# PSUM re-partitioning for the attention phase: score tiles as single banks, row maxima kept in PSUM, PSUM pools opened and closed per phase

A Trainium2 kernel in Tile, reviewed for correctness before it was run.

## The reference

~~~python
import math
import jax, jax.numpy as jnp
from jax import lax
import numpy as np
D_MODEL = 1024
BATCH = 1
SEQ = 1024
DEPTH = 2
N_EVEN = (DEPTH + 1) // 2
N_ODD = DEPTH // 2
RMS_EPS = 1e-6
LN_EPS = 1e-5
W_A = D_MODEL
CONV_K = 31
A_GROUPS = 8
H_B = 4
DQK_B = D_MODEL // (2 * H_B)
DV_B = D_MODEL // H_B
W_B = H_B * DV_B
CHUNK = 64
H_C = 8
QK_NOPE = 128
QK_ROPE = 64
V_HEAD = 128
Q_LORA = 3 * D_MODEL // 8
KV_LORA = D_MODEL // 4
W_C = H_C * V_HEAD
Q_BLOCK = 128
ROPE_THETA = 10000.0
D_GROUPS = 4
D_GROUP_CH = D_MODEL // 8
W_D = D_GROUPS * D_GROUP_CH
EVEN_SIZES = (W_A, W_A, W_A, H_B * DQK_B, H_B * DQK_B, W_B, W_B, W_B, 4 * H_B)
ODD_SIZES = (Q_LORA, KV_LORA, QK_ROPE, W_D, W_C, W_D)
P_EVEN = sum(EVEN_SIZES)
P_ODD = sum(ODD_SIZES)
kernel_name = "hybrid_conv_mlstm_mla_fnet_encoder"
def split_cols(p, sizes):
    idx = [int(i) for i in np.cumsum(sizes)[:-1]]
    return jnp.split(p, idx, axis=-1)
def rms_norm(x, g):
    xf = x.astype(jnp.float32)
    y = xf * lax.rsqrt(jnp.mean(xf * xf, axis=-1, keepdims=True) + RMS_EPS)
    return (y * g.astype(jnp.float32)).astype(x.dtype)
def group_layer_norm(x, g, b, groups):
    B, S, C = x.shape
    xf = x.astype(jnp.float32).reshape(B, S, groups, C // groups)
    mu = jnp.mean(xf, axis=-1, keepdims=True)
    xc = xf - mu
    var = jnp.mean(xc * xc, axis=-1, keepdims=True)
    y = (xc * lax.rsqrt(var + LN_EPS)).reshape(B, S, C)
    return (y * g.astype(jnp.float32) + b.astype(jnp.float32)).astype(x.dtype)
def depthwise_conv_centred(x, w, b):
    K = w.shape[0]
    y = lax.conv_general_dilated(
        x, w[:, None, :].astype(x.dtype), window_strides=(1,),
        padding=[(K // 2, K // 2)], dimension_numbers=("NWC", "WIO", "NWC"),
        feature_group_count=x.shape[-1])
    return y + b.astype(x.dtype)
def rope_tables(positions):
    inv = ROPE_THETA ** (-jnp.arange(0, QK_ROPE, 2, dtype=jnp.float32) / QK_ROPE)
    ang = positions.astype(jnp.float32)[..., None] * inv
    return jnp.cos(ang), jnp.sin(ang)
def apply_rope(x, cos, sin):
    half = x.shape[-1] // 2
    xf = x.astype(jnp.float32)
    x1, x2 = xf[..., :half], xf[..., half:]
    return jnp.concatenate([x1 * cos - x2 * sin, x1 * sin + x2 * cos], axis=-1).astype(x.dtype)
def mlstm_chunkwise(q, k, v, i_pre, f_pre):
    B, H, S, dk = q.shape
    dv = v.shape[-1]
    nc = S // CHUNK
    f32 = jnp.float32
    def chunks(a):
        return jnp.moveaxis(a.reshape(B, H, nc, CHUNK, *a.shape[3:]), 2, 0)
    qc = chunks(q.astype(f32))
    kc = chunks(k.astype(f32) * (dk ** -0.5))
    vc = chunks(v.astype(f32))
    ic = chunks(i_pre.astype(f32))
    bc = jnp.cumsum(chunks(jax.nn.log_sigmoid(f_pre.astype(f32))), axis=-1)
    tril = jnp.tril(jnp.ones((CHUNK, CHUNK), dtype=bool))
    def step(carry, inp):
        C, n, m = carry
        qb, kb, vb, ib, bb = inp
        D = jnp.where(tril, bb[..., :, None] - bb[..., None, :] + ib[..., None, :], -jnp.inf)
        a = bb + m[..., None]
        m_t = jnp.maximum(a, jnp.max(D, axis=-1))
        Dw = jnp.exp(D - m_t[..., None])
        aw = jnp.exp(a - m_t)
        s = jnp.einsum('bhtd,bhsd->bhts', qb, kb) * Dw
        num = jnp.einsum('bhts,bhsv->bhtv', s, vb) + aw[..., None] * jnp.einsum('bhtd,bhdv->bhtv', qb, C)
        den = jnp.sum(s, axis=-1) + aw * jnp.einsum('bhtd,bhd->bht', qb, n)
        h = num / jnp.maximum(jnp.abs(den), jnp.exp(-m_t))[..., None]
        bL = bb[..., -1]
        g = bL[..., None] - bb + ib
        m_new = jnp.maximum(bL + m, jnp.max(g, axis=-1))
        wk = jnp.exp(g - m_new[..., None])
        decay = jnp.exp(bL + m - m_new)
        C_new = decay[..., None, None] * C + jnp.einsum('bhs,bhsd,bhsv->bhdv', wk, kb, vb)
        n_new = decay[..., None] * n + jnp.einsum('bhs,bhsd->bhd', wk, kb)
        return (C_new, n_new, m_new), h
    init = (jnp.zeros((B, H, dk, dv), f32), jnp.zeros((B, H, dk), f32), jnp.zeros((B, H), f32))
    _, hs = lax.scan(step, init, (qc, kc, vc, ic, bc))
    return jnp.moveaxis(hs, 0, 2).reshape(B, H, S, dv)
def even_layer(x, g_pre, g_post, w_in, b_gate, conv_w, conv_b, gn_g, gn_b, hn_g, w_out):
    B, S, _ = x.shape
    h = rms_norm(x, g_pre)
    p = h @ w_in
    a_val, a_gate, z_a, q, k, v, o, z_b, gates = split_cols(p, EVEN_SIZES)
    u = a_val * jax.nn.sigmoid(a_gate)
    u = depthwise_conv_centred(u, conv_w, conv_b)
    u = jax.nn.silu(group_layer_norm(u, gn_g, gn_b, A_GROUPS))
    y_a = u * jax.nn.silu(z_a)
    to_heads = lambda t, d: t.reshape(B, S, H_B, d).transpose(0, 2, 1, 3)
    qh, kh, vh = to_heads(q, DQK_B), to_heads(k, DQK_B), to_heads(v, DV_B)
    gt = (gates.astype(jnp.float32) + b_gate.astype(jnp.float32)).reshape(B, S, 4, H_B).transpose(2, 0, 3, 1)
    i_f, f_f, i_b, f_b = gt[0], gt[1], gt[2], gt[3]
    h_fwd = mlstm_chunkwise(qh, kh, vh, i_f, f_f)
    fl = lambda t: jnp.flip(t, axis=2)
    h_bwd = fl(mlstm_chunkwise(fl(qh), fl(kh), fl(vh), fl(i_b), fl(f_b)))
    hm = (h_fwd + h_bwd).transpose(0, 2, 1, 3)
    hm = rms_norm(hm, hn_g.reshape(H_B, DV_B)).astype(x.dtype)
    hm = jax.nn.sigmoid(o.reshape(B, S, H_B, DV_B)) * hm
    y_b = hm.reshape(B, S, W_B) * jax.nn.silu(z_b)
    y = jnp.concatenate([y_a, y_b], axis=-1) @ w_out
    return x + rms_norm(y, g_post)
def odd_layer(x, cos, sin, g_pre, g_post, w_in, g_q, w_uq, g_kv, w_ukv, w_fd, w_out):
    B, S, _ = x.shape
    h = rms_norm(x, g_pre)
    p = h @ w_in
    c_q, c_kv, k_r, f_in, z_c, z_d = split_cols(p, ODD_SIZES)
    qh = (rms_norm(c_q, g_q) @ w_uq).reshape(B, S, H_C, QK_NOPE + QK_ROPE)
    q_nope = qh[..., :QK_NOPE]
    q_rope = apply_rope(qh[..., QK_NOPE:], cos[:, :, None, :], sin[:, :, None, :])
    kv = (rms_norm(c_kv, g_kv) @ w_ukv).reshape(B, S, H_C, QK_NOPE + V_HEAD)
    k_nope, v = kv[..., :QK_NOPE], kv[..., QK_NOPE:]
    k_rope = apply_rope(k_r, cos, sin)
    scale = (QK_NOPE + QK_ROPE) ** -0.5
    nb = S // Q_BLOCK
    blk = lambda t: jnp.moveaxis(t.reshape(B, nb, Q_BLOCK, *t.shape[2:]), 1, 0)
    def attend(qs):
        qn, qr = qs
        s = jnp.einsum('bqhd,bkhd->bhqk', qn, k_nope) + jnp.einsum('bqhr,bkr->bhqk', qr, k_rope)
        pr = jax.nn.softmax(s.astype(jnp.float32) * scale, axis=-1).astype(v.dtype)
        return jnp.einsum('bhqk,bkhd->bqhd', pr, v)
    att = lax.map(attend, (blk(q_nope), blk(q_rope)))
    att = jnp.moveaxis(att, 0, 1).reshape(B, S, W_C)
    y_c = att * jax.nn.silu(z_c)
    fg = f_in.astype(jnp.float32).reshape(B, S, D_GROUPS, D_GROUP_CH)
    fr = jnp.real(jnp.fft.fft2(fg, axes=(1, 3), norm="ortho")).astype(x.dtype).reshape(B, S, W_D)
    y_d = (fr @ w_fd) * jax.nn.silu(z_d)
    y = jnp.concatenate([y_c, y_d], axis=-1) @ w_out
    return x + rms_norm(y, g_post)
def setup_inputs(seed: int = 0) -> dict:
    key = jax.random.key(seed)
    ks = jax.random.split(key, 24)
    f32 = jnp.float32
    nrm = lambda k, shape, fan_in: jax.random.normal(k, shape, f32) * (fan_in ** -0.5)
    gain = lambda k, shape: 1.0 + 0.05 * jax.random.normal(k, shape, f32)
    small = lambda k, shape: 0.02 * jax.random.normal(k, shape, f32)
    x = jax.random.normal(ks[0], (BATCH, SEQ, D_MODEL), f32)
    positions = (jnp.arange(SEQ, dtype=jnp.int32)[None, :]
                 + jax.random.randint(ks[1], (BATCH, 1), 0, 1024, dtype=jnp.int32))
    fbias = jnp.linspace(3.0, 6.0, H_B, dtype=f32)
    gate_base = jnp.concatenate([jnp.zeros((H_B,), f32), fbias, jnp.zeros((H_B,), f32), fbias])
    even_b_gate = gate_base[None, :] + 0.1 * jax.random.normal(ks[2], (N_EVEN, 4 * H_B), f32)
    return {
        "x": x,
        "positions": positions,
        "even_g_pre": gain(ks[3], (N_EVEN, D_MODEL)),
        "even_g_post": gain(ks[4], (N_EVEN, D_MODEL)),
        "even_w_in": nrm(ks[5], (N_EVEN, D_MODEL, P_EVEN), D_MODEL),
        "even_b_gate": even_b_gate,
        "even_conv_w": nrm(ks[6], (N_EVEN, CONV_K, W_A), CONV_K),
        "even_conv_b": small(ks[7], (N_EVEN, W_A)),
        "even_gn_g": gain(ks[8], (N_EVEN, W_A)),
        "even_gn_b": small(ks[9], (N_EVEN, W_A)),
        "even_hn_g": gain(ks[10], (N_EVEN, W_B)),
        "even_w_out": nrm(ks[11], (N_EVEN, W_A + W_B, D_MODEL), W_A + W_B),
        "odd_g_pre": gain(ks[12], (N_ODD, D_MODEL)),
        "odd_g_post": gain(ks[13], (N_ODD, D_MODEL)),
        "odd_w_in": nrm(ks[14], (N_ODD, D_MODEL, P_ODD), D_MODEL),
        "odd_g_q": gain(ks[15], (N_ODD, Q_LORA)),
        "odd_w_uq": nrm(ks[16], (N_ODD, Q_LORA, H_C * (QK_NOPE + QK_ROPE)), Q_LORA),
        "odd_g_kv": gain(ks[17], (N_ODD, KV_LORA)),
        "odd_w_ukv": nrm(ks[18], (N_ODD, KV_LORA, H_C * (QK_NOPE + V_HEAD)), KV_LORA),
        "odd_w_fd": nrm(ks[19], (N_ODD, W_D, W_D), W_D),
        "odd_w_out": nrm(ks[20], (N_ODD, W_C + W_D, D_MODEL), W_C + W_D),
    }
def reference(x, positions, even_g_pre, even_g_post, even_w_in, even_b_gate, even_conv_w,
              even_conv_b, even_gn_g, even_gn_b, even_hn_g, even_w_out, odd_g_pre, odd_g_post,
              odd_w_in, odd_g_q, odd_w_uq, odd_g_kv, odd_w_ukv, odd_w_fd, odd_w_out):
    cos, sin = rope_tables(positions)
    h = x
    for layer in range(DEPTH):
        j = layer // 2
        if layer % 2 == 0:
            h = even_layer(h, even_g_pre[j], even_g_post[j], even_w_in[j], even_b_gate[j],
                           even_conv_w[j], even_conv_b[j], even_gn_g[j], even_gn_b[j],
                           even_hn_g[j], even_w_out[j])
        else:
            h = odd_layer(h, cos, sin, odd_g_pre[j], odd_g_post[j], odd_w_in[j], odd_g_q[j],
                          odd_w_uq[j], odd_g_kv[j], odd_w_ukv[j], odd_w_fd[j], odd_w_out[j])
    return h
_drawn_inputs = setup_inputs
def setup_inputs(seed=0):
    import zlib
    import numpy as np
    out = dict(_drawn_inputs(seed))
    spreads = {}
    factors = {'even_gn_b': 4.39, 'odd_g_q': 8.0, 'odd_g_kv': 7.344}
    for name, (base, spread) in spreads.items():
        noise = np.random.default_rng([zlib.crc32(name.encode()), seed]).standard_normal(out[name].shape)
        drawn = base * np.exp(spread * noise) if base else spread * noise
        out[name] = __import__('jax').numpy.asarray(drawn.astype(out[name].dtype))
    for name, factor in factors.items():
        out[name] = (out[name] * factor).astype(out[name].dtype)
    return out
~~~

## The kernel before

This version passed the check below.

Parts that the change does not touch are left out, as marked.

~~~python
import math
from contextlib import ExitStack
import concourse.bass as bass
import concourse.tile as tile
from concourse import mybir
from concourse._compat import with_exitstack
F32 = mybir.dt.float32
F32R = mybir.dt.float32r
I32 = mybir.dt.int32
BF16 = mybir.dt.bfloat16
AF = mybir.ActivationFunctionType
ALU = mybir.AluOpType
AX = mybir.AxisListType
P = 128
S = 1024
D = 1024
NT = S // P
NK = D // P
H = 4
DQK = 128
DV = 256
G = 8
TAPS = 31
PADL = TAPS // 2
HC = 8
RMS_EPS = 1e-6
LN_EPS = 1e-5
NEG = -(2.0 ** 100)
SB = 3
ST_BUFS = 9
E_BUFS = 3
ES_BUFS = 1
EH_BUFS = 2
PTS = [6]*7+[2]
CSP = [752]*8
EB = 3
CB = 6
OFFS = 12
FE = 4
HB = 4
SBF = 4
PN = 2
GN = 3
LN = 2
FPAD = 1080
LPRI = 200
FN = 8
RN = 99
# ... lines 49 to 51 left out
SPRI = 300
NE = 5
PAIRS = (8,9,10,6,7,5,0,1,2,3,4)
ORD = (1,2,3,-1,-2,4,-3,-4)
SEQ = "A1 Z0 C0 A2 C1 K0 A3 Z2 C2 A4 C3 O0 A5 Z4 C4 A6 C5 K1 A7 Z6 C6 C7 O1 K2 O2 O3".split()
TS = 'VVVV'
MP = 'VP'
ESP = 'PPPP'
ETP = 'PPPPPPP'
MAGIC = 0x5F3759DF
RINT = 12582912.0
C_GPRE0, C_CONVB, C_GNG, C_GNB, C_HNG = 0, 8, 16, 24, 32
C_GPRE1, C_GQ, C_GKV = 40, 48, 51
N_COLS = 53
K_ID, K_INV, N_CST = 0, 128, 160
K_TRIF, K_TRIB, K_LAST, K_FIRST, K_ONE, K_MF, K_MB, K_SEL = 0, 128, 256, 384, 512, 640, 768, 896
N_CG = 920
FI = 0
LO = ('v_v_v___', '__u__u__')
CT = 344
ST0 = 'VUTSGK'
E_CE, E_CO, E_SE, E_SO, N_DFT = 0, 258, 514, 770, 1026
@with_exitstack
def hybrid_encoder(ctx: ExitStack, tc: tile.TileContext, d):
    nc = tc.nc
    V, A, PL, T = nc.vector, nc.scalar, nc.gpsimd, nc.tensor
    PSUM = bass.MemoryType.PSUM
    DRAM = bass.MemoryType.DRAM
    def f(ap):
        return ap.bitcast(F32)
    const = ctx.enter_context(tc.tile_pool(name="const", bufs=1))
    small = ctx.enter_context(tc.tile_pool(name="small", bufs=3))
    wr_pool = ctx.enter_context(tc.tile_pool(name="wrp", reuse_waits="tile", bufs=2))
    right, tail = ctx.enter_context(ExitStack()), ctx.enter_context(ExitStack())
    wpool = right.enter_context(tc.tile_pool(name="wpool", bufs=3, side="right"))
    pages_ = ExitStack()
    pages = pages_.enter_context(tc.tile_pool(name="pages", bufs=8, side="right"))
    conv_ = ExitStack()
    cvp = conv_.enter_context(tc.tile_pool(name="cvp", reuse_waits="tile", bufs=2, side="right"))
    psc = ctx.enter_context(tc.tile_pool(name="psc", bufs=1, space=PSUM))
    ps0_ = ExitStack()
    ps0 = ps0_.enter_context(tc.tile_pool(name="ps0", bufs=7, space=PSUM))
    w_cols = 1024
    dram = ctx.enter_context(tc.tile_pool(name="dram", bufs=1, space=DRAM))
# ... lines 96 to 99 left out
    def mm_tile():
        return psm.tile([P, 1024], F32, tag="mm", name=nm("mm"))
    ring = [0]
    w_act = [True]
    def a_tile():
# ... lines 105 to 107 left out
        return psa.tile([P, 512], F32, tag="a", bufs=2, name=nm("a"))
    def d_tile():
        return psa.tile([P, 512], F32, tag="d", bufs=1, name=nm("d"))
    def c_tile():
        return psc.tile([P, 512], F32, tag="c", bufs=1, name=nm("c"))
    def bank():
        return ps0.tile([P, 512], F32, tag="s", bufs=7, name=nm("s"))
    def page(i, dt=F32R):
        return pages.tile([P, 512], dt, tag=f"pg{i}", name=nm("pg"))
    cst = const.tile([P, N_CST], F32, name="cst")
    nc.sync.dma_start(out=cst, in_=d["cst"])
    cols = const.tile([P, N_COLS], F32, name="cols")
    nc.sync.dma_start(out=cols, in_=d["cols"])
    ident = cst[:, K_ID:K_ID + P]
    def rsqrt(v, n, tg="rs"):
        vh = small.tile([P, 16], F32, tag=tg + "v", name=nm("rsv"))[:, :n]
        y = small.tile([P, 16], F32, tag=tg + "y", name=nm("rsy"))[:, :n]
        t = small.tile([P, 16], F32, tag=tg + "t", name=nm("rst"))[:, :n]
# ... lines 126 to 135 left out
    def rms_scale(ss, n, width):
        v = small.tile([P, 16], F32, tag="rsin", name=nm("rsin"))[:, :n]
# ... lines 138 to 140 left out
    def wload(src, n, bufs=None, pool=None, tags=("wh", "wl")):
        raw = wr_pool.tile([P, w_cols], F32, tag="wr", name=nm("wr"))[:, :n]
        pool = pool or wpool
        m = w_cols if tags[0] == "wh" else n
        hi = pool.tile([P, m], F32R, tag=tags[0], bufs=bufs, name=nm("wh"))[:, :n]
        lo = pool.tile([P, m], F32R, tag=tags[1], bufs=bufs, name=nm("wl"))[:, :n]
# ... lines 147 to 153 left out
    def wload0(src):
        raw = wr_pool.tile([P, 1024], F32, tag="wr", name=nm("wr"))
        hi = wpool.tile([P, 1024], F32R, tag="wh", name=nm("wh"))
        lo = wpool.tile([P, 1024], F32R, tag="wl", name=nm("wl"))
# ... lines 158 to 161 left out
        return hi, lo
    def mm3(out, lh, ll, rh, rl, start, stop, shared=False):
        T.matmul(out, lh, rh, start=start, stop=False, skip_group_check=shared)
        T.matmul(out, lh, rl, start=False, stop=False, skip_group_check=shared)
        T.matmul(out, ll, rh, start=False, stop=stop, skip_group_check=shared)
    def split_act_dve(hi, lo, src):
        A.activation(hi, src, AF.Copy)
        V.tensor_tensor(out=lo, in0=src, in1=f(hi), op=ALU.subtract)
# ... lines 170 to 172 left out
    def split_act_pool(hi, lo, src):
        A.activation(hi, src, AF.Copy)
        PL.tensor_tensor(out=lo, in0=src, in1=f(hi), op=ALU.subtract)
    def cm_unit(w, nk, xh, xl):
        hi, lo = w
        ps = mm_tile()
# ... lines 179 to 186 left out
    def prenorm_half(xt, gcol, xh, xl, half):
        xn = []
        for j in range(4):
            junk = work.tile([P, 1024], BF16, tag="S", bufs=4, name=nm("junk"))
            ss = small.tile([P, 1], F32, tag="ss", name=nm("ss"))
# ... lines 192 to 210 left out
    def x_acc():
        return [psa.tile([P, 512], F32, tag="a", bufs=2, name=nm("x")) for _ in range(2)] + [c_tile(), d_tile()]
    def op_tools(wname, n, y_ring, y_src):
        def w_src(c, kk):
            return d[wname][(c * 2 * n + kk) * P:(c * 2 * n + kk + 1) * P, :]
        def w_load(c, kk):
            t = wr_pool.tile([P, 1024], F32, tag="wr", name=nm("wr"))
            nc.sync.dma_start(out=t, in_=w_src(c, kk))
            return t
        def w_split(raw):
            hi = wpool.tile([P, 1024], F32R, tag="wh", name=nm("wh"))
            lo = wpool.tile([P, 1024], F32R, tag="wl", name=nm("wl"))
# ... lines 223 to 232 left out
        def y_split(raw):
            hi, lo = y_ring("yh"), y_ring("yl")
            split_act_dve(hi, lo, raw)
            return hi, lo
        def prod(acc, i, w, y):
            for r in range(2):
                ws = slice(r * 512, (r + 1) * 512)
                for j in range(4):
                    ts_ = slice(j * P, (j + 1) * P)
                    mm3(acc[j], y[r][0][:, ts_], y[r][1][:, ts_], w[0][:, ws], w[1][:, ws],
                        i + r == 0, i == n - 1 and r == 1)
        def block(w_raw, y_raw, acc, i):
            w = w_split(w_raw)
            prod(acc, i, w, [y_split(t) for t in y_raw])
# ... lines 247 to 256 left out
    def op_half(ysb, ss, xr):
        s1 = small.tile([P, 4], F32, tag="oss1", name=nm("oss1"))
# ... lines 259 to 263 left out
    ydp = [[dram.tile([P, 2, 512], F32, name=f"yd0_{k}_{i}") for i in range(2)] for k in range(8)]
    yd0 = [[ydp[k // 2][i][:, k % 2, :] for i in range(2)] for k in range(16)]
    x1d = [dram.tile([P, D], F32, name=f"x1d_{t}") for t in range(NT)]
    xt_all = d["x"]
    vd, kqd, fod = ([[dram.tile([P, 1024], F32, name=f"{n_}_{h}_{i}") for i in range(2)] for h in range(H)]
                    for n_ in ("vd", "kqd", "fod"))
    zad = [[dram.tile([P, 512], F32, name=f"zad_{g}_{i}") for i in range(2)] for g in range(G)]
    rowsd = [dram.tile([48, 512], F32, name=f"rowsd_{i}") for i in range(2)]
    l0 = ExitStack()
    l0a = l0.enter_context(tc.tile_pool(name="l0a", reuse_waits="tile", bufs=1))
    xb = [[(page(q), page(q)) for _ in range(4)] for q in range(4)]
    xh, xl = ([[xb[2 * half + k // 4][k % 4][i] for half in range(2)] for k in range(NK)] for i in range(2))
    rsx = l0a.tile([P, NT], F32, name="rsx")
    rsh = l0a.tile([P, NT], F32, name="rsh")
    ones2 = l0a.tile([P, 2], F32R, name="ones2")
    V.memset(f(ones2), 1.0)
    colA, colW, colD, colQ, colF = (l0a.tile([P, NT, 8], F32, name=f"col{n_}") for n_ in "AWDQF")
    gnq = l0a.tile([P, 24], F32, name="gnq")
# ... lines 282 to 285 left out
    rawp = ph1.enter_context(tc.tile_pool(name="rawp", reuse_waits="tile", bufs=4))
    rsb = rawp.tile([P, S], F32, name="rsb", bufs=1)
    gates = rawp.tile([P, NT, 16], F32, name="gates", bufs=1)
    bgate = rawp.tile([P, 16], F32, name="bgate", bufs=1)
    cwh = rawp.tile([P, G, TAPS], F32, name="cwh", bufs=1)
    def raw_tile(dt=F32):
        return rawp.tile([P, 1024], dt, tag="raw", bufs=4, name=nm("raw"))
    work = ExitStack()
    xp = work.enter_context(tc.tile_pool(name="l0x", reuse_waits="tile", bufs=4))
    raw = [[xp.tile([P, 512], F32, tag="xin", bufs=16, name=nm("xin")) for _ in range(NK)] for _ in range(2)]
# ... lines 296 to 302 left out
    def wv_load(i, m, split, hi, lo):
        r = wr_pool.tile([P, 1024], F32, tag="wr", name=nm("wr"))[:, :m * 272]
# ... lines 305 to 309 left out
    def first_load(q):
        if q == "u":
            fu_w.append(wload(d["wa"][len(fu_w) * P:(len(fu_w) + 1) * P, :], 1024))
        elif q == "v":
            i = len(wv)
            wv.append(wv_load(i, 3, split_act_dve, raw_tile(F32R), raw_tile(F32R)) if i < 2 else
                      wv_load(2, 2, split_act_pool, wpool.tile([P, 1024], F32R, tag="wh", name=nm("wh")),
                              wpool.tile([P, 1024], F32R, tag="wl", name=nm("wl"))))
# ... lines 318 to 323 left out
    for half in range(2):
        hs_ = slice(half * 512, (half + 1) * 512)
        acc = xp.tile([P, 512], F32, tag="xacc", bufs=2, name=nm("xacc"))
        A.activation(acc, raw[half][0], AF.Square)
        for k in range(1, NK):
            sq = xp.tile([P, 512], F32, tag="xsq", bufs=3, name=nm("xsq"))
            A.activation(sq, raw[half][k], AF.Square)
            (PL if half == 0 else V).tensor_tensor(out=acc, in0=acc, in1=sq, op=ALU.add)
        ah_ = xp.tile([P, 512], F32R, tag="xah", bufs=2, name=nm("xah"))
        al_ = xp.tile([P, 512], F32R, tag="xal", bufs=2, name=nm("xal"))
# ... lines 334 to 340 left out
        ssum = small.tile([P, 4], F32, tag="oss1", name=nm("xss"))
# ... lines 342 to 350 left out
    def acc_tile(shape=(P, 1024), dt=F32):
        return cvp.tile(list(shape), dt, tag="acc", bufs=2, name=nm("acc"))
    def half_tile(tag, shape=(P, 512), dt=F32):
        return cvp.tile(list(shape), dt, tag=tag, bufs=1, name=nm(tag))
    def ct_tile(shape=(P, CT), dt=F32):
        return cvp.tile(list(shape), dt, tag="ct", bufs=2, name=nm("ct"))
    def v_gates():
        n = 272
        for tt in range(NT):
            if tt % 4 == 0:
                v0 = wr_pool.tile([P, 1024], F32, tag="wr", name=nm("wr"))
# ... lines 362 to 371 left out
    def gate_prep():
# ... lines 373 to 401 left out
        rr = [cvp.tile([36, S], F32, tag="u", bufs=2, name=nm("rr")), acc_tile((36, S))]
# ... lines 403 to 465 left out
    def u_tile():
        u = cvp.tile([P, S + TAPS - 1], F32, tag="u", bufs=2, name=nm("u"))
        PL.memset(u[:, 0:PADL], 0.0)
        PL.memset(u[:, PADL + S:], 0.0)
        return u, u[:, PADL:PADL + S]
    def u_gate(uc, ps, hs_):
        V.tensor_tensor(out=uc[:, hs_], in0=ps, in1=rsb[:, hs_], op=ALU.mult)
        A.activation(uc[:, hs_], uc[:, hs_], AF.Tanh)
    def u_value(uc, ps, hs_):
        V.scalar_tensor_tensor(out=uc[:, hs_], in0=uc[:, hs_], scalar=1.0, in1=ps, op0=ALU.add, op1=ALU.mult)
        PL.tensor_tensor(out=uc[:, hs_], in0=uc[:, hs_], in1=rsb[:, hs_], op=ALU.mult)
# ... lines 477 to 496 left out
    def kq_last():
        w = [wload(d["whd"][whd_row(H - 1, 1) + kk * P:whd_row(H - 1, 1) + (kk + 1) * P, :], 1024) for kk in range(2)]
        for pr in range(4):
            ps, js2 = bank(), slice((pr % 2) * 512, (pr % 2 + 1) * 512)
            if pr % 2 == 0:
                t = wr_pool.tile([P, 1024], F32, tag="wr", name=nm("wr"))
# ... lines 503 to 527 left out
    def conv_finish(g, acc):
        st = small.tile([P, 8, 6], F32, tag="bns", name=nm("bns"))
        mv = small.tile([P, 8, 2], F32, tag="bnm", name=nm("bnm"))
# ... lines 531 to 538 left out
        v = small.tile([P, 16], F32, tag="bnv", name=nm("bnv"))
# ... lines 540 to 569 left out
    sp = ph1.enter_context(tc.tile_pool(name="sp0", reuse_waits="tile", bufs=4))
# ... lines 571 to 574 left out
    for k in range(4):
# ... lines 576 to 584 left out
        for lst, tg, src, split in ((s2, "s2", r11, split_act_pool), (s1, "s1", r22, split_act_dve),
                                    (s3, "s3", r21, split_act_dve), (s4, "s4", r12, split_act_pool)):
            lst.append(halves(sp.tile([P, 1024], F32R, tag=tg, bufs=4, name=nm(tg))))
# ... lines 588 to 592 left out
    def u_split(src, e, n=1024):
        hi = wpool.tile([P, 1024], F32R, tag="wh", name=nm("wh"))
        lo = wpool.tile([P, 1024], F32R, tag="wl", name=nm("wl"))
        (split_act_pool if e == "P" else split_act_dve)(hi[:, 0:n], lo[:, 0:n], src[:, 0:n])
        return hi, lo
    def eng(i):
        return PL if TS[i] == "P" else V
    def u_prod(o, w, c, xs, first=False):
        for k in range(4):
            ks = slice(c * 512 + k * P, c * 512 + (k + 1) * P)
            mm3(o, w[0][:, ks], w[1][:, ks], *xs[k], first and k == 0, k == 3, True)
    def t_prod(o, w, xs, first=False):
        for s in range(2):
            for j in range(2):
# ... lines 607 to 611 left out
    def pair_a(row_u, row_v, out):
# ... lines 613 to 615 left out
        t = wr_pool.tile([P, 1024], F32, tag="wr", name=nm("wr"))
# ... lines 617 to 645 left out
    def pair_t(row_u, row_v, out, scaled):
        b11 = wr_pool.tile([P, 1024], F32, tag="wr", name=nm("wr"))
# ... lines 648 to 675 left out
        t2 = wr_pool.tile([P, 1024], F32, tag="wr", name=nm("wr"))
# ... lines 677 to 749 left out
    def even_v():
        return [cvp.tile([P, S + TAPS - 1], F32, tag="u", bufs=2, name=nm("v"))[:, 0:4 * (DV + 1)].rearrange(
# ... lines 752 to 762 left out
    def l0_consts():
# ... lines 764 to 766 left out
        t = wr_pool.tile([P, 1024], F32, tag="wr", name=nm("wr"))
# ... lines 768 to 793 left out
    ps0 = ps0_.enter_context(tc.tile_pool(name="ps1", bufs=2, space=PSUM))
    l0c = l0.enter_context(tc.tile_pool(name="l0c", reuse_waits="tile", bufs=1))
    l0w = ExitStack()
    work = l0w.enter_context(tc.tile_pool(name="l0", reuse_waits="tile", bufs=2))
    def kv_load(h):
# ... lines 799 to 801 left out
        v = even_v() if h % 2 == 0 else [work.tile([P, 4, DV + 1], F32, tag="vh", bufs=2, name=nm("v")) for _ in range(2)]
# ... lines 803 to 808 left out
    def a_tile():
        return ps0.tile([P, 512], F32, tag="o", bufs=2, name=nm("o"))
    def b_tile():
        return ps0.tile([P, 512], F32, tag="b", bufs=2, name=nm("b"))
    def p_tile():
        return ps0.tile([P, 512], F32, tag="p", bufs=1, name=nm("p"))
    def row_bcast(ps, q, half, stop):
        rs_ = slice(64 * half, 64 * half + 48)
        T.matmul(ps, selr[rs_, q:q + 1].broadcast_to([48, P]), rows[rs_, :], start=True, stop=stop)
    def mlstm(h):
# ... lines 819 to 821 left out
        for i in range(2):
# ... lines 823 to 836 left out
            sb = work.tile([P, 512], F32, tag="S", bufs=SBF, name=nm("S"))
            A.activation(sb, ps, AF.Copy, scale=DQK ** -0.5)
            ss_.append(sb)
        hs = [work.tile([P, 4, DV], F32, tag="h", bufs=HB, name=nm("h")) for _ in range(2)]
        sq = small.tile([P, 8], F32, tag="hsq", name=nm("hsq"))
        state = [{}, {}]
        def prep(dd, q, i):
# ... lines 844 to 855 left out
            kw = l0c.tile([P, 2, 512], F32, tag=("kq", "vh")[dd], bufs=2, name=nm("kw"))
# ... lines 857 to 861 left out
        def step(dd, n):
# ... lines 863 to 873 left out
            if n < NT - 1:
# ... lines 875 to 877 left out
                C = work.tile([P, DV + 1], F32, tag="C", bufs=CB, name=nm("C"))
# ... lines 879 to 884 left out
            r = small.tile([P, 2], F32, tag="hr", name=nm("hr"))
# ... lines 886 to 891 left out
            else:
                V.scalar_tensor_tensor(out=hs[i][:, j, :], in0=o[:, 0:DV], scalar=r[:, 1:2],
                                       in1=hs[i][:, j, :], op0=ALU.mult, op1=ALU.add)
                jk = work.tile([P, DV], BF16, tag="hj", bufs=2, name=nm("hj"))
# ... lines 896 to 909 left out
    def fo_tiles():
        return [l0c.tile([P, 4, DV], F32, tag="fo", bufs=2, name=nm("fo")) for _ in range(2)]
# ... lines 912 to 941 left out
    def l0_tile(tag, bufs, shape=(P, 1024), dt=F32, pool=None):
        return (pool or work).tile(list(shape), dt, tag=tag, bufs=bufs, name=nm("t" + tag))
    accd = [dram.tile([P, 2, 512], F32, name=f"accd_{j}") for j in range(4)]
# ... lines 945 to 958 left out
    def early(q, t, s):
        i = (s - t) % n
        if s == 0:
            accs[q] = [ps0.tile([P, 512], F32, tag="m", bufs=2, name=nm("m")) for _ in range(2)]
# ... lines 963 to 974 left out
        for r in range(2):
            for j in range(2):
                js = slice(j * P, (j + 1) * P)
                mm3(accs[q][j], hi[:, r, js], lo[:, r, js], *w[r], s + r == 0, s == n - 1 and r == 1)
        if s == n - 1:
            for j in range(2):
# ... lines 981 to 1004 left out
    while left:
        fill()
    ps0_.close()
    conv_.close()
    xrp = l0w.enter_context(tc.tile_pool(name="xrp", reuse_waits="tile", bufs=4, side="right"))
    psm = ctx.enter_context(tc.tile_pool(name="psm", bufs=2, space=PSUM))
    psa = ctx.enter_context(tc.tile_pool(name="psa", bufs=2, space=PSUM))
    def a_tile():
        ring[0] += 1
        if ring[0] % 3 == 0:
            return d_tile()
        return psa.tile([P, 512], F32, tag="a", bufs=2, name=nm("a"))
    acc0, acc1 = op_acc(0), x_acc()
# ... lines 1018 to 1049 left out
    ss1, ss2 = (small.tile([P, 8], F32, tag="oss", name=nm("oss")) for _ in range(2))
# ... lines 1051 to 1074 left out
    def x1_rows(half, ysb, ss, xr, junk):
# ... lines 1076 to 1078 left out
        s1 = small.tile([P, 4], F32, tag="oss1", name=nm("ss"))
# ... lines 1080 to 1115 left out
    yd1 = [dram.tile([P, S], F32, name=f"yd1_{k}") for k in range(12)]
    ud = [dram.tile([P, S], F32, name=f"ud_{k}") for k in range(22)]
    p1d = [dram.tile([P, 512], F32, name=f"p1d_{k}") for k in range(NE)]
    l0d = l0.enter_context(tc.tile_pool(name="l0d", reuse_waits="tile", bufs=1))
    work = ExitStack()
    sp = work.enter_context(tc.tile_pool(name="sp", reuse_waits="tile", bufs=4))
    def s_tile(tag, dt=F32R, bufs=4):
        return sp.tile([P, 1024], dt, tag=tag, bufs=bufs, name=nm(tag))
    def c_tiles(tag, bufs=2):
        return (l0d if tag == "rsb" else l0c).tile([P, 1024], F32, tag=tag, bufs=bufs, name=nm("t" + tag))
# ... lines 1126 to 1135 left out
    def p_tile():
        pring[0] += 1
        i = pring[0] % 6
        if i in (2, 5):
            return psm.tile([P, 512], F32, tag="mm", name=nm("p"))
        return (d_tile, c_tile)[i % 3]() if i < 2 else psa.tile([P, 512], F32, tag="a", bufs=2, name=nm("p"))
    def e_tile():
        pring[0] += 1
        return c_tile() if pring[0] % 3 == 0 else psm.tile([P, 512], F32, tag="mm", name=nm("p"))
# ... lines 1145 to 1150 left out
    def u_split(src, n=1024, split=split_act_pool):
        hi = wpool.tile([P, 1024], F32R, tag="wh", name=nm("wh"))
        lo = wpool.tile([P, 1024], F32R, tag="wl", name=nm("wl"))
        split(hi[:, 0:n], lo[:, 0:n], src[:, 0:n])
        return hi, lo
    def u_raw(u, tag=None):
        t = c_tiles(tag) if tag else wr_pool.tile([P, 1024], F32, tag="wr", name=nm("wr"))
# ... lines 1158 to 1160 left out
    gd = [[dram.tile([P, 512], F32, name=f"gd_{q}_{k}") for k in range(4)] for q in range(2)]
# ... lines 1162 to 1168 left out
    def g_part(kk):
        if kk == 0:
            t = s_tile("s2")
            raw = wr_pool.tile([P, w_cols], F32, tag="wr", name=nm("wr"))[:, :256]
# ... lines 1173 to 1191 left out
    with tc.high_priority(offset=SPRI):
        x1_rows(1, ysb2, ss2, xr, lambda: sp.tile([P, 1024], BF16, tag="r", bufs=2, name=nm("junk")))
# ... lines 1194 to 1208 left out
    one = l0c.tile([P, 1], F32, name="one1")
    V.memset(one, 1.0)
    sqc = l0c.tile([P, 2 * NT], F32, name="sqc")
# ... lines 1212 to 1283 left out
    csd = dram.tile([P, 512], F32, name="csd")
    def rope_tables():
        pi = small.tile([P, 16], I32, tag="rsv", name="pi")[:, 0:NT]
        nc.sync.dma_start(out=pi, in_=d["pos"])
        pf = small.tile([P, 16], F32, tag="rsy", name="pf")[:, 0:NT]
        V.tensor_copy(pf, pi)
        cs = l0c.tile([P, 2, NT, 32], F32, tag="rows", name="cs")
# ... lines 1291 to 1316 left out
    def latent_scale():
        latent_sums()
        rqk = small.tile([P, 16], F32, tag="sqk", name="rqk")
# ... lines 1320 to 1379 left out
    keep = l1.enter_context(tc.tile_pool(name="l1keep", reuse_waits="tile", bufs=1))
    cqh = [[keep.tile([P, 512], F32R, name=f"cqh_{k}_{i}") for i in range(2)] for k in range(3)]
    cql = [[keep.tile([P, 512], F32R, name=f"cql_{k}_{i}") for i in range(2)] for k in range(3)]
    ckh = [[keep.tile([P, 512], F32R, name=f"ckh_{k}_{i}") for i in range(2)] for k in range(2)]
    ckl = [[keep.tile([P, 512], F32R, name=f"ckl_{k}_{i}") for i in range(2)] for k in range(2)]
    krh = keep.tile([P, S], F32R, name="krh")
    krl = keep.tile([P, S], F32R, name="krl")
    l1b = ExitStack()
    wb = l1b.enter_context(tc.tile_pool(name="l1b", reuse_waits="tile", bufs=1))
    def latents():
        for half in range(2):
            hs_ = slice(half * 512, (half + 1) * 512)
            for (u0, hi, lo) in ((16, [t[half] for t in cqh], [t[half] for t in cql]),
                                 (19, [t[half] for t in ckh], [t[half] for t in ckl]),
                                 (21, [krh[:, hs_]], [krl[:, hs_]])):
                for k in range(len(hi)):
                    t = wb.tile([P, 512], F32, tag="uc", bufs=6, name=nm("uc"))
                    nc.sync.dma_start(out=t, in_=ud[u0 + k][:, hs_])
                    split_act_dve(hi[k], lo[k], t)
    with tc.tile_pool(name="fn", reuse_waits="tile", bufs=1) as fn:
        a0 = [fn.tile([P, 512], F32R, name=f"a0_{i}") for i in range(8)]
        alt = fn.tile([1, 258], F32R, name="alt")
        ar = fn.tile([1, 258], F32, name="ar")
        mh = fn.tile([1, 512], F32R, name="mh")
        ml = fn.tile([1, 512], F32R, name="ml")
        def pair(pool, tag, bufs):
            return [pool.tile([P, 512], F32R, tag=tag, bufs=bufs, name=nm(tag)) for _ in range(2)]
        def part(src, *place):
            t = fn.tile([P, 512], F32, tag="fl", bufs=4, name=nm("fl"))
# ... lines 1409 to 1416 left out
        for q in range(4):
            if q == 2:
                pages_.close()
                fn2 = fm.enter_context(tc.tile_pool(name="fn2", reuse_waits="tile", bufs=1))
                gs[1].extend(part(gd[1][k], fn2, "fa", 16) for k in range(4))
                latents()
                dfth = fn2.tile([P, 2, N_DFT], F32R, name="dfth")
                dftl = fn2.tile([P, 2, N_DFT], F32R, name="dftl")
                yv = fn2.tile([P, S], F32, name="yv")
                pr = [fn2.tile([P, 258], F32, name=f"pr{i}") for i in range(2)]
                for st in range(2):
                    for c0, c1 in ((0, 514), (514, N_DFT)):
                        raw = wr_pool.tile([P, 1024], F32, tag="wr", name=nm("dr"))[:, 0:c1 - c0]
# ... lines 1430 to 1449 left out
            if q == 0:
                pt = a_tile()
                for k in range(4):
                    mm3(pt[0:1, :], fe[1][k][0][:, 0:1], fe[1][k][1][:, 0:1], *g_[k], k == 0, k == 3)
                split_act_dve(mh, ml, pt[0:1, :])
        for nt in range(4):
            ns = slice(nt * P, (nt + 1) * P)
            zt = [fn.tile([P, 512], F32, tag="fl", bufs=4, name=nm("zt")) for _ in range(2)]
            for i in range(2):
                nc.sync.dma_start(out=zt[i], in_=ud[8 + nt][:, i * 512:(i + 1) * 512])
            for q, (c0, n) in enumerate(((E_CE, 258), (E_CO, 256), (E_SE, 256), (E_SO, 256))):
                pt = a_tile()
                for st in range(2):
                    mm3(pt[:, 0:n], ah[q][st][:, ns], al[q][st][:, ns],
                        dfth[:, st, c0:c0 + n], dftl[:, st, c0:c0 + n], st == 0, st == 1 and q > 0)
                if q == 0:
                    T.matmul(pt[:, 0:n], mh[:, ns], alt, start=False, stop=False)
                    T.matmul(pt[:, 0:n], ml[:, ns], alt, start=False, stop=True)
                if q == 0 or q == 1:
                    A.activation(pr[q][:, 0:n], pt[:, 0:n], AF.Copy)
# ... lines 1470 to 1476 left out
            for i in range(2):
                hs_ = slice(i * 512, (i + 1) * 512)
                V.scalar_tensor_tensor(out=zt[i], in0=zt[i], scalar=0.5, in1=yv[:, hs_], op0=ALU.mult, op1=ALU.mult)
                nc.scalar.dma_start(out=yd1[8 + nt][:, hs_], in_=zt[i])
        fm.close()
    l1b.close()
    def a_tile():
        return psa.tile([P, 512], F32, tag="a", bufs=2, name=nm("a"))
    atl = ExitStack()
    al_ = atl.enter_context(tc.tile_pool(name="atl", reuse_waits="tile", bufs=2))
    csT = al_.tile([P, 2, NT, 32], F32, tag="kh0", bufs=1, name="csT")
    nc.sync.dma_start(out=csT.rearrange("p a t c -> p (a t c)"), in_=csd)
    cosT, sinT = csT[:, 0], csT[:, 1]
    def q_rope(g, w):
        if g == 0:
            qr = al_.tile([P, NT, 4, 64], F32, tag="qr", bufs=1, name=nm("qr"))
        for t in range(0, NT, 2):
            if g == 1 and t % 4 == 0:
                qr = al_.tile([P, 4, 4, 64], F32, tag="ql", name=nm("qr"))
            pt = a_tile()
            for j in range(2):
                for k in range(3):
                    ws = slice(k * 256, (k + 1) * 256)
                    mm3(pt[:, j * 256:(j + 1) * 256], tt_slices(cqh[k], t + j), tt_slices(cql[k], t + j),
                        w[0][:, ws], w[1][:, ws], k == 0, k == 2)
            pv = pt.rearrange("p (t h c) -> p t h c", t=2, h=8)
            m = []
            for tab in (cosT, sinT):
                m.append(al_.tile([P, 2, 8, 32], F32, tag="qrt", name=nm("rot")))
                V.tensor_tensor(out=m[-1], in0=pv, in1=tab[:, t:t + 2, None, :].broadcast_to([P, 2, 8, 32]),
                                op=ALU.mult)
            t_ = t if g == 0 else t % 4
# ... lines 1509 to 1517 left out
    qrd = dram.tile([P, NT * 256], F32, name="qrd")
# ... lines 1519 to 1522 left out
    def v_page(h, q):
# ... lines 1524 to 1526 left out
        w, vh, vl = wv[pr]
        pt = a_tile()
        for j in range(2):
            tt = 2 * q + j
            for k in range(2):
                mm3(pt[:, j * 256:(j + 1) * 256], tt_slices(ckh[k], tt), tt_slices(ckl[k], tt),
                    w[0][:, k * 256:(k + 1) * 256], w[1][:, k * 256:(k + 1) * 256], k == 0, k == 1)
        vh.append(at.tile([P, 512], F32R, tag="vh", bufs=4, name=nm("vh")))
        vl.append(at.tile([P, 512], F32R, tag="vl", bufs=4, name=nm("vl")))
        split_act_dve(vh[q], vl[q], pt)
    def load_w(h, *parts):
        for i in parts:
# ... lines 1539 to 1541 left out
    def prep_q(h):
        s_ = hd[h]
        th = al_.tile([P, S], F32R, tag="qh", name=nm("qh"))
        tl = al_.tile([P, S], F32R, tag="ql", name=nm("ql"))
        split_act_dve(th, tl, cm_unit(s_["w0"], 3, cqh, cql))
        s_["q"] = (th, tl)
    def prep_k(h, i):
        s_ = hd[h]
        hi, lo = s_["w1"]
        pt = a_tile()
        for k in range(2):
            ks = slice(k * P, (k + 1) * P)
            mm3(pt, hi[:, ks], lo[:, ks], ckh[k][i], ckl[k][i], k == 0, k == 1)
        th = al_.tile([P, 512], F32R, tag=f"kh{i}", bufs=1, name=nm("kh"))
        tl = al_.tile([P, 512], F32R, tag=f"kl{i}", bufs=1, name=nm("kl"))
        split_act_dve(th, tl, pt)
        s_[f"k{i}"] = (th, tl)
    def prep_r(h, i):
        if i == 0:
            hd[h]["r"] = al_.tile([P, S], F32R, tag="qrt", name=nm("qrt"))
        qt = hd[h]["r"][:, i * 512:(i + 1) * 512]
        qd = al_.tile([P, 4, 2, 64], F32, tag="qd", bufs=1, name=nm("qd"))
        for dup in range(2):
            PL.tensor_scalar(out=qd[:, :, dup, :], in0=qrs[h // 4][:, 4 * i:4 * i + 4, h % 4, :],
                             scalar1=1.0, scalar2=1.0, op0=ALU.mult, op1=ALU.mult)
        pt = a_tile()
        for j in range(4):
            T.transpose(out=pt[:, j * P:(j + 1) * P],
                        in_=qd[:, j].rearrange("p a b -> p (a b)"), identity=ident)
        A.activation(qt, pt, AF.Copy)
        ls = slice(64 - 64 * i, 128 - 64 * i)
        V.tensor_tensor(out=qt[ls], in0=pt[ls], in1=f(qt[ls]), op=ALU.subtract)
    def scores(h, kt):
        s_ = hd[h]
        (qh, ql), (kh, kl), qt = s_["q"], s_[f"k{kt // 4}"], s_["r"]
        ls = slice((kt % 4) * P, (kt % 4 + 1) * P)
        ks = slice(kt * P, (kt + 1) * P)
        ps = mm_tile()
        for i in range(2):
            qs = slice(i * 512, (i + 1) * 512)
            mm3(ps[:, qs], kh[:, ls], kl[:, ls], qh[:, qs], ql[:, qs], True, False)
            T.matmul(ps[:, qs], krh[:, ks], qt[:, qs], start=False, stop=False)
        for i in range(2):
            qs, r_ = slice(i * 512, (i + 1) * 512), slice(64 * i, 64 * i + 64)
            T.matmul(ps[:, qs], krl[r_, ks], qt[r_, qs], start=False, stop=True)
        st = at.tile([P, S], F32, tag="st", bufs=ST_BUFS, name=nm("st"))
        A.activation(st, ps, AF.Copy)
        if kt == 0:
            s_["st"] = []
        elif kt == 1:
            s_["acc"] = at.tile([P, S], F32, tag="acc", bufs=1, name=nm("acc"))
            V.tensor_tensor(out=s_["acc"], in0=s_["st"][0], in1=ps, op=ALU.max)
        else:
            V.tensor_tensor(out=s_["acc"], in0=s_["acc"], in1=ps, op=ALU.max)
        s_["st"].append(st)
    def maxima(h):
        s_ = hd[h]
        m = small.tile([P, 8], F32, tag="sm", name=nm("sm"))
        mb = at.tile([P, S], F32, tag="mb", bufs=1, name=nm("mb"))
        pts = [a_tile() for _ in range(2)]
        for i in range(2):
            for j in range(4):
                T.transpose(out=pts[i][:, j * P:(j + 1) * P],
                            in_=s_["acc"][:, (4 * i + j) * P:(4 * i + j + 1) * P], identity=ident)
            V.reduce_max(out=m[:, 4 * i:4 * i + 4], in_=pts[i].rearrange("p (j c) -> p j c", j=4), axis=AX.X)
        for i in range(2):
            pt = a_tile()
            for j in range(4):
                T.transpose(out=pt[:, j * P:(j + 1) * P],
                            in_=m[:, 4 * i + j:4 * i + j + 1].broadcast_to([P, P]), identity=ident)
            A.activation(mb[:, i * 512:(i + 1) * 512], pt, AF.Copy)
        s_["mb"] = mb
    def e_parts(e):
        eh = at.tile([P, S], F32R, tag="eh", bufs=EH_BUFS, name=nm("eh"))
        el = at.tile([P, S], F32R, tag="el", bufs=EH_BUFS, name=nm("el"))
        split_act_dve(eh, el, e)
        return eh, el
    def weigh(h, kt):
        s_ = hd[h]
        st = s_["st"][kt]
        sc = st
        st = at.tile([P, S], F32, tag="e", bufs=E_BUFS, name=nm("e"))
        V.tensor_tensor(out=st, in0=sc, in1=s_["mb"], op=ALU.subtract)
        A.activation(st, st, AF.Exp, scale=scale)
        if kt == 0:
            s_["es"] = at.tile([P, S], F32, tag="es", bufs=ES_BUFS, name=nm("es"))
            PL.tensor_scalar(out=s_["es"], in0=st, scalar1=1.0, scalar2=1.0, op0=ALU.mult, op1=ALU.mult)
        else:
            PL.tensor_tensor(out=s_["es"], in0=s_["es"], in1=st, op=ALU.add)
        s_["eh"], s_["el"] = e_parts(st)
    def values(h, kt):
        s_ = hd[h]
        if kt == 0:
            s_["po"] = [c_tile(), d_tile()]
        _, vh, vl = wv[h // 2]
        vs = slice((kt % 2) * 256 + (h % 2) * P, (kt % 2) * 256 + (h % 2 + 1) * P)
        for i in range(2):
            qs = slice(i * 512, (i + 1) * 512)
            mm3(s_["po"][i], vh[kt // 2][:, vs], vl[kt // 2][:, vs], s_["eh"][:, qs], s_["el"][:, qs],
                kt == 0, kt == NT - 1)
    def finish(h):
        s_ = hd[h]
        zt = at.tile([P, S], F32, tag="zt", bufs=1, name=nm("zt"))
        nc.sync.dma_start(out=zt, in_=ud[h])
# ... lines 1646 to 1652 left out
        r = small.tile([P, 8], F32, tag="rsum", name=nm("rsum"))
# ... lines 1654 to 1672 left out
    wpool = as_.enter_context(tc.tile_pool(name="wpa", reuse_waits="tile", bufs=2, side="right"))
    at = as_.enter_context(tc.tile_pool(name="at", reuse_waits="tile", bufs=2, side="right"))
    one = at.tile([P, 1], F32, name="one", bufs=1)
# ... lines 1676 to 1680 left out
    for h in range(HC + 1):
        for kt in range(NT):
            if h < HC:
                scores(h, kt)
            if h > 0:
                weigh(h - 1, kt)
                values(h - 1, kt)
                if h % 2 == 0 and h < HC and kt % 2 == 1:
                    v_page(h, kt // 2)
            if h + 1 < HC:
                if kt == 1:
                    prep_q(h + 1)
                    if h + 2 < HC:
                        load_w(h + 2, 0)
                if kt == 4:
                    prep_k(h + 1, 0)
                if kt == 0 and h == 3:
                    qrs[1] = al_.tile([P, NT, 4, 64], F32, tag="qr", bufs=1, name=nm("qr"))
                    nc.sync.dma_start(out=qrs[1].rearrange("p t h c -> p (t h c)"), in_=qrd)
                if kt in (4, 6):
                    prep_r(h + 1, (kt - 4) // 2)
        if h < HC:
            maxima(h)
# ... lines 1704 to 1707 left out
        if h > 0:
            finish(h - 1)
    atl.close()
    l1.close()
    def a_tile():
        ring[0] += 1
        if ring[0] % 3 == 0:
            return d_tile()
        return psa.tile([P, 512], F32, tag="a", bufs=2, name=nm("a"))
    w_act[0] = True
    with ExitStack() as os_:
        w_cols = 1024
        wpool = os_.enter_context(tc.tile_pool(name="wp1", reuse_waits="tile", bufs=3))
        yp = os_.enter_context(tc.tile_pool(name="yp1", reuse_waits="tile", bufs=6))
        k1, k2 = (4, 5, 0), (1, 2, 3)
        n = len(k1)
        w_src, w_load, w_split, y_load, y_split, prod, block = op_tools(
            "wout1", n, lambda tag: yp.tile([P, 512], F32R, tag=tag, name=nm(tag)),
            lambda k, half: yd1[k][:, half * 512:(half + 1) * 512])
        def y_tile(tag, bufs):
            return yp.tile([P, 512], F32, tag=tag, bufs=bufs, name=nm(tag))
        def junk1():
            return at.tile([P, 512], BF16, tag="vh", bufs=4, name=nm("junk"))
        acc0 = op_acc(0)
        a11, a12, b11 = [], [], []
        for i in range(n):
            b11.append(yp.tile([P, 1024], F32, tag="b", bufs=3, name=nm("b")))
# ... lines 1735 to 1737 left out
        ysb2, ysb1 = ([at.tile([P, S], F32, tag="st", bufs=ST_BUFS, name=nm("ysb")) for _ in range(4)] for _ in range(2))
# ... lines 1739 to 1762 left out
        gp1 = at.tile([P, D], F32, tag="eh", bufs=EH_BUFS, name="gp1")
        nc.sync.dma_start(out=gp1, in_=d["g_post1"].broadcast_to([P, D]))
        ss1, ss2 = (small.tile([P, 8], F32, tag="oss", name=nm("oss")) for _ in range(2))
# ... lines 1766 to 1781 left out
        xr = [at.tile([P, S], F32, tag=tg, bufs=b_, name=nm("xr"))
# ... lines 1783 to 1793 left out
        for i in range(n):
            w = w_load(0, k1[i])
            sub(V, w, b11[i], w)
            t = at.tile([P, S], F32, tag=("el", "el", "eh")[i], bufs=EH_BUFS, name=nm("a22"))
# ... lines 1798 to 1803 left out
        for i in range(n):
            places = [(at, "e", E_BUFS)] * 2 if i == 0 else [(wpool, "wh", 3), (wpool, "wl", 3)]
            hl = [pl.tile([P, 1024], F32R, tag=tg, bufs=b_, name=nm("w4")) for pl, tg, b_ in places]
            for r in range(2):
                cs = slice(r * 512, (r + 1) * 512)
                w = yp.tile([P, 512], F32, tag="a2", name=nm("w4r"))
# ... lines 1810 to 1818 left out
        xr = [at.tile([P, S], F32, tag=tg, bufs=b_, name=nm("xr"))
# ... lines 1820 to 1823 left out
        for j in range(4):
# ... lines 1825 to 1832 left out
            junk = at.tile([P, 512], BF16, tag="vh", bufs=4, name=nm("junk"))
            A.activation(junk, t[:, f0], AF.Square, accum_out=ss2[:, j:j + 1])
            s1 = small.tile([P, 1], F32, tag="oss2", name=nm("oss2"))
# ... lines 1836 to 1939 left out
def kernel(**inputs):
# ... lines 1941 to 1947 left out
    for name, a in _prep(inputs).items():
        arrays[f"in_{name}_dram"] = a
        d[name] = nc.dram_tensor(f"in_{name}_dram", a.shape, _mybir.dt.from_np(a.dtype), kind="ExternalInput").ap()
    d["out"] = nc.dram_tensor("out_0_dram", (S, D), _mybir.dt.from_np(_np.dtype("float32")), kind="ExternalOutput").ap()
# ... lines 1952 to 1956 left out
~~~

## The change

The attention phase gets its own PSUM pool. `psq` replaces the two double-bank `mm` tiles and two `a` tiles with four interchangeable single-bank tiles, one `d` bank for the value product, and a two-bank `mb` tile. Scores and the query projection work in 512-column halves, so a bank is freed as soon as its half is drained. The broadcast row maxima stay in PSUM, where `weigh` reads them directly, which saves two ScalarE copies per head. The old `psm`/`psa` layout is rebuilt for the output projection.

~~~diff
--- before.py
+++ after.py
@@ -1006,10 +1006,11 @@
         fill()
     ps0_.close()
     conv_.close()
     xrp = l0w.enter_context(tc.tile_pool(name="xrp", reuse_waits="tile", bufs=4, side="right"))
-    psm = ctx.enter_context(tc.tile_pool(name="psm", bufs=2, space=PSUM))
-    psa = ctx.enter_context(tc.tile_pool(name="psa", bufs=2, space=PSUM))
+    ps1_ = ExitStack()
+    psm = ps1_.enter_context(tc.tile_pool(name="psm", bufs=2, space=PSUM))
+    psa = ps1_.enter_context(tc.tile_pool(name="psa", bufs=2, space=PSUM))
     def a_tile():
         ring[0] += 1
         if ring[0] % 3 == 0:
             return d_tile()
@@ -1479,10 +1480,15 @@
                 V.scalar_tensor_tensor(out=zt[i], in0=zt[i], scalar=0.5, in1=yv[:, hs_], op0=ALU.mult, op1=ALU.mult)
                 nc.scalar.dma_start(out=yd1[8 + nt][:, hs_], in_=zt[i])
         fm.close()
     l1b.close()
+    ps1_.close()
+    ps2_ = ExitStack()
+    psq = ps2_.enter_context(tc.tile_pool(name="psq", bufs=4, reuse_waits="tile", space=PSUM))
     def a_tile():
-        return psa.tile([P, 512], F32, tag="a", bufs=2, name=nm("a"))
+        return psq.tile([P, 512], F32, tag="a", bufs=4, name=nm("a"))
+    def d_tile():
+        return psq.tile([P, 512], F32, tag="d", bufs=1, name=nm("d"))
     atl = ExitStack()
     al_ = atl.enter_context(tc.tile_pool(name="atl", reuse_waits="tile", bufs=2))
     csT = al_.tile([P, 2, NT, 32], F32, tag="kh0", bufs=1, name="csT")
     nc.sync.dma_start(out=csT.rearrange("p a t c -> p (a t c)"), in_=csd)
@@ -1542,9 +1548,16 @@
     def prep_q(h):
         s_ = hd[h]
         th = al_.tile([P, S], F32R, tag="qh", name=nm("qh"))
         tl = al_.tile([P, S], F32R, tag="ql", name=nm("ql"))
-        split_act_dve(th, tl, cm_unit(s_["w0"], 3, cqh, cql))
+        hi, lo = s_["w0"]
+        for i in range(2):
+            hs_ = slice(i * 512, (i + 1) * 512)
+            pt = a_tile()
+            for k in range(3):
+                ks = slice(k * P, (k + 1) * P)
+                mm3(pt, hi[:, ks], lo[:, ks], cqh[k][i], cql[k][i], k == 0, k == 2)
+            split_act_dve(th[:, hs_], tl[:, hs_], pt)
         s_["q"] = (th, tl)
     def prep_k(h, i):
         s_ = hd[h]
         hi, lo = s_["w1"]
@@ -1575,42 +1588,42 @@
         s_ = hd[h]
         (qh, ql), (kh, kl), qt = s_["q"], s_[f"k{kt // 4}"], s_["r"]
         ls = slice((kt % 4) * P, (kt % 4 + 1) * P)
         ks = slice(kt * P, (kt + 1) * P)
-        ps = mm_tile()
+        ps = [a_tile() for _ in range(2)]
         for i in range(2):
             qs = slice(i * 512, (i + 1) * 512)
-            mm3(ps[:, qs], kh[:, ls], kl[:, ls], qh[:, qs], ql[:, qs], True, False)
-            T.matmul(ps[:, qs], krh[:, ks], qt[:, qs], start=False, stop=False)
+            mm3(ps[i], kh[:, ls], kl[:, ls], qh[:, qs], ql[:, qs], True, False)
+            T.matmul(ps[i], krh[:, ks], qt[:, qs], start=False, stop=False)
         for i in range(2):
             qs, r_ = slice(i * 512, (i + 1) * 512), slice(64 * i, 64 * i + 64)
-            T.matmul(ps[:, qs], krl[r_, ks], qt[r_, qs], start=False, stop=True)
+            T.matmul(ps[i], krl[r_, ks], qt[r_, qs], start=False, stop=True)
         st = at.tile([P, S], F32, tag="st", bufs=ST_BUFS, name=nm("st"))
-        A.activation(st, ps, AF.Copy)
         if kt == 0:
             s_["st"] = []
         elif kt == 1:
             s_["acc"] = at.tile([P, S], F32, tag="acc", bufs=1, name=nm("acc"))
-            V.tensor_tensor(out=s_["acc"], in0=s_["st"][0], in1=ps, op=ALU.max)
-        else:
-            V.tensor_tensor(out=s_["acc"], in0=s_["acc"], in1=ps, op=ALU.max)
+        for i in range(2):
+            qs = slice(i * 512, (i + 1) * 512)
+            A.activation(st[:, qs], ps[i], AF.Copy)
+            if kt > 0:
+                V.tensor_tensor(out=s_["acc"][:, qs], in0=(s_["st"][0] if kt == 1 else s_["acc"])[:, qs],
+                                in1=ps[i], op=ALU.max)
         s_["st"].append(st)
     def maxima(h):
         s_ = hd[h]
         m = small.tile([P, 8], F32, tag="sm", name=nm("sm"))
-        mb = at.tile([P, S], F32, tag="mb", bufs=1, name=nm("mb"))
+        mb = psq.tile([P, S], F32, tag="mb", bufs=1, name=nm("mb"))
         pts = [a_tile() for _ in range(2)]
         for i in range(2):
             for j in range(4):
                 T.transpose(out=pts[i][:, j * P:(j + 1) * P],
                             in_=s_["acc"][:, (4 * i + j) * P:(4 * i + j + 1) * P], identity=ident)
             V.reduce_max(out=m[:, 4 * i:4 * i + 4], in_=pts[i].rearrange("p (j c) -> p j c", j=4), axis=AX.X)
         for i in range(2):
-            pt = a_tile()
             for j in range(4):
-                T.transpose(out=pt[:, j * P:(j + 1) * P],
-                            in_=m[:, 4 * i + j:4 * i + j + 1].broadcast_to([P, P]), identity=ident)
-            A.activation(mb[:, i * 512:(i + 1) * 512], pt, AF.Copy)
+                c = 4 * i + j
+                T.transpose(out=mb[:, c * P:(c + 1) * P], in_=m[:, c:c + 1].broadcast_to([P, P]), identity=ident)
         s_["mb"] = mb
     def e_parts(e):
         eh = at.tile([P, S], F32R, tag="eh", bufs=EH_BUFS, name=nm("eh"))
         el = at.tile([P, S], F32R, tag="el", bufs=EH_BUFS, name=nm("el"))
@@ -1708,8 +1721,13 @@
         if h > 0:
             finish(h - 1)
     atl.close()
     l1.close()
+    ps2_.close()
+    psm = ctx.enter_context(tc.tile_pool(name="psm1", bufs=2, reuse_waits="tile", space=PSUM))
+    psa = ctx.enter_context(tc.tile_pool(name="psa1", bufs=2, reuse_waits="tile", space=PSUM))
+    def d_tile():
+        return psa.tile([P, 512], F32, tag="d", bufs=1, name=nm("d"))
     def a_tile():
         ring[0] += 1
         if ring[0] % 3 == 0:
             return d_tile()
~~~

## The check

The check is the build for the chip, then a run in the instruction-level simulator with its race detector on. The run must end, and the outputs must be finite and agree with the reference within bounds. The ways it can end:

A. it passes
B. a data race: two accesses to the same memory (SBUF, PSUM or DRAM) that nothing orders, a PSUM bank conflict among them
C. a semaphore race: a wait that different increments can meet, or an increment or clear that is not ordered with a wait and can change what the wait sees
D. deadlock or hang: instructions wait on each other for ever, whether the build finds the cycle, the simulator stops, or the run times out
E. NaN or inf turns up in an output or on the way
F. wrong values: finite, but they differ from the reference by more than the check allows
G. a read of memory that was never written or still holds another tile's data, or an access out of bounds
H. the build refuses the kernel: no space, an operand or instruction that the hardware rules do not allow, or a check of the builder such as low-precision accumulation
I. the chip stops the program with an error

## The review, before the run

**Bank count.** `psc` holds 1 bank throughout. Before attention, `mm` takes 2×2, `a` 2 and `d` 1, for a total of 8. During attention, `a` takes 4, `d` 1 and `mb` ([P, 1024] F32) 2, again 8. After `ps2_.close()`, `psm1` takes 4 and `psa1` 3, again 8. All three fit exactly.

**Pool lifetime.** `psm`/`psa` now live in `ps1_`, closed after `l1b.close()`. Existing code already closes `ps0_` while younger SBUF pools are open, so PSUM pools nest apart from SBUF pools, and `psq` sits directly on `psc`. The shown FNet code drains every `pt` before the close. `po` is last needed by `finish(7)` and `mb` by `weigh(7, 7)`, both before `ps2_.close()`.

**Name rebinding.** `a_tile` and `d_tile` are redefined before attention. `d_tile`, `psm` and `psa` are rebound before the final `a_tile`, `x_acc` and `op_tools` run. Closures look these names up when called, so `values` gets `psq`'s `d`, and the last phase gets `psa1`'s.

**Slots of the merged `a` tag.** Each user holds its tiles locally: `scores` 2, `prep_q`, `q_rope` and `finish` 1 at a time, `prep_k`/`prep_r`/`v_page` 1, `maxima` 2. No shown holder needs a fifth `a` tile to release its first.
- `scores` drains into `st`. Nine slots cover eight of head h-1 plus one, and `weigh(h-1, 0)` frees the next before `scores(h, 1)`.
- `v_page(h, kt // 2)` follows the last `values(h-1, kt)` on that page.
- Every slot wait points backwards in code order, so no cycle appears.

**`mb` with one slot.** `maxima(h)` writes it after all eight `weigh(h-1, kt)` calls of that trip. The next trip's `weigh(h, ·)` reads it. Tile orders the PE writes against the DVE reads. All 8×128 columns are written by `T.transpose(out=mb[:, c * P:(c + 1) * P], ...)`, and no slice crosses a bank. Several transposes sharing one bank is what `pts` already does.

**Operand rules.** `weigh` has `sc` in SBUF and `mb` in PSUM. The Trainium skill's "PSUM — Partial Sum Buffer" page allows VectorE one PSUM tensor input, so this is legal. GpSimd touches only `st` and `es` there. A VectorE read across two banks already occurred with the old `ps`.

**Accumulation groups.** In `scores`, two groups are open at once, in `ps[0]` and `ps[1]`, which are separate banks. Each starts once in `mm3(..., True, False)` and stops with its `krl` product. This is the same bank separation as the old halves of one `mm` tile.

**ACT and DVE on one bank.** The copy to `st` and the max into `acc` both read `ps[i]`. The same skill page says such reads collide if simultaneous. The old code had the same pair on one tile and passed, because Tile serialises accesses to the same bank.

**Indices.** At `kt == 1` the max reads `st[0][:, qs]`. Later trips read `acc[:, qs]`, and `kt == 0` skips it. `prep_q` writes both halves of `th` and `tl` from `cqh[k][i]`, with `k == 0` / `k == 2` as group ends. Its weight slicing matches `prep_k`.

**Numerics.** The products and their accumulation order per column look unchanged, assuming the elided `cm_unit` uses the same k order. Dropping the fp32 copy of `mb` changes no values.

**Least trusted place.** `reuse_waits="tile"` is new on PSUM pools: first writes in `psq` and `psm1` must wait for each old tile on the overlapping banks. Every tile here covers whole banks, so byte overlap equals bank overlap. The other exposure is elided code: a leftover `mm_tile()` in `finish` or the preparation lines would hit a closed pool. The shown `mm_tile`/`cm_unit` users in attention were both converted. A leftover SBUF `mb` tag in `at` would be harmless.

Chances: A 0.81, B 0.04, C 0.01, D 0.05, E 0.01, F 0.02, G 0.02, H 0.04, I 0.00

Forecast: A

## The result

The version passed the check. It also gave the right result on a Trainium2 chip.

## Which parts matter

Each of these was run through the same check:

- the change without its part at lines 1546 to 1588 (from `split_act_dve(th, tl, cm_unit(s_["w0"], 3, cqh, cql))`) of the kernel before: was refused by the build ("AssertionError: assertion failed: !self.released /   line 1673, in hybrid_encoder: prep_q(0) /   line 1552, in prep_q: split_act_dve(th, tl, cm_unit(s_["w0"], 3, cqh, cql))")
- the change without its part at lines 1608 to 1712 (from `pt = a_tile()`) of the kernel before: was refused by the build ("AssertionError: assertion failed: !self.released /   line 1968, in kernel: hybrid_encoder(tc, d) /   line 1746, in hybrid_encoder: acc0 = op_acc(0)")

## Why

**What the runs decide.** The full version passed and gave the right result on the chip. Both runs with a part left out were refused with the same assertion, `!self.released`. They settle pool lifetime and nothing else.

- Without the part that starts in `prep_q`, the trace names `split_act_dve(th, tl, cm_unit(s_["w0"], 3, cqh, cql))` under `prep_q(0)`. The full change has already run `ps1_.close()`, and `cm_unit` asks `mm_tile()` for a tile of the closed `psm`. That part also holds the rewritten product side of `scores`, whose old line was `ps = mm_tile()`.
- Without the part from `pt = a_tile()` in `maxima` to the lines added after `l1.close()`, the refusal comes at `acc0 = op_acc(0)`. The missing lines include the new `psm1` and `psa1`, so the names `psm` and `psa` still meant the closed pools. The body of `op_acc` is left out above; which name it reached first is not shown.

So closing `ps1_` forces two edits: every user in attention must leave the old `psm` and `psa` (`mm_tile`, and the old `a_tile` and `d_tile`), and the pools must be opened again before the output projection. The change makes both.

**What reading adds (not isolated by a run).**

*Banks.* `psc` holds 1. Attention adds `a` 4, `d` 1 and `mb` 2, which makes 8. Afterwards `psm1` takes 4 and `psa1` 3, again 8. Leaving `ps2_` open would ask for more than 8 once both later pools hold tiles (not run alone).

*The four-bank `a` tag.* `scores` and `maxima` take two tiles at a time; `prep_q`, `prep_k`, `prep_r` and `v_page` take one. Each is drained by `A.activation`, `split_act_dve`, `V.tensor_tensor` or `V.reduce_max` in the same function. In the lines shown, no release waits for a later allocation.

*The single `mb` slot.* In trip h of the head loop, the eight `weigh(h - 1, kt)` calls come first in code and read the old `mb`; `maxima(h)` follows and writes the new one. The writer therefore waits for earlier readers. Had `maxima(h)` stood before those calls, the new tile would have waited for readers later in code than itself, and the build would have had to move those readers ahead of it (not run).

*Operand rules.* The Trainium skill's "PSUM — Partial Sum Buffer" page says a VectorE instruction may take at most one tensor input from PSUM, and a second reads as zeros with no error. In `V.tensor_tensor(out=st, in0=sc, in1=s_["mb"], op=ALU.subtract)`, `sc` is the SBUF score tile, so only one input is in PSUM. A version that also took the scores straight from PSUM would have broken this rule (not run). The same page bars GpSimd from PSUM; the GpSimd lines in `weigh` use `st` and `es`.

*Accumulation.* `ps[0]` and `ps[1]` are separate one-bank tiles, so the `start=True` of one cannot clear the bits of the other while both groups are open. Each half fills its bank with 512 fp32 columns; two smaller groups open at once in one bank and quadrant, each with its own `start=True`, would lose that (not run).

*Halves.* `scores` slices `st`, `acc` and `st[0]` with the same `qs`, and `prep_q` fills both halves of `th` and `tl`.

**Not settled.** No run shows whether `reuse_waits="tile"` is needed on the PSUM pools, whether fewer than four `a` banks would do, or whether the change is faster. The lines left out of `finish` and of the attention setup cannot be checked by reading; the full version's passing run covered them.

## On a chip

The same PSUM page says that two engines on one bank and quadrant at once raise `PSUM_COLLISION` and that colliding reads return wrong data; here ScalarE and VectorE both read `ps[i]`, and only their ordering keeps them apart. The chip run gave the right result, so no such fault showed there. Nothing shown gives its timing or how many times it was run.

## The review in hindsight

The forecast was right. The deciding steps were the bank totals for each phase and the check that every shown old user of `psm` and `psa` was converted or rebound.

The review also named the weak spot correctly: "a leftover `mm_tile()` in `finish` or the preparation lines would hit a closed pool". The first run with a part left out fails in just this way, with `cm_unit` in `prep_q` as the leftover. The rebinding paragraph likewise covers the rebinding of `psm` and `psa` that the second run removed.

The review put `reuse_waits="tile"` first among its doubts because it was new on PSUM, and gave the reason against the doubt itself: every tile covers whole banks. No run tests that setting by itself. The partial versions broke on released pools, the second doubt. The chances for D and H were set close together, while the partial versions shown all fell under H.

## What to carry to other kernels

When a pool that stayed open to the end of the kernel is closed early, list every function that allocates from it, helpers called through helpers included, and every name that a later phase looks up when called. In both partial versions the build refused a tile asked of a closed pool; a stale name that points at a pool still open does not meet that assertion. Then add up the PSUM banks for each phase, since all eight may be in use. When a value is moved from SBUF to PSUM, check each reader for a second PSUM input and for GpSimd.
